# A change to a kernel

A Trainium2 kernel in raw Bass. Each change is traced through the code before it is run; then its result is given, and at the end why.

## The inputs

From the reference program:

~~~python
D_MODEL = 1024
BATCH = 1
SEQ = 1024
DEPTH = 1
DEC_BATCH = 8
DEC_SEQ = 4
PAST_LEN = 256
PAGE_SIZE = 128
W_MIX = D_MODEL
W_A = W_MIX // 4
H_A = 4
DH_A = W_A // H_A
SB_QBLOCK = 128
SB_BIAS_INIT = -6.0
W_B = W_MIX // 4
G_B = 4
DG_B = W_B // G_B
GMLP_CHUNK = 128
W_C = W_MIX // 4
G_C = 4
DG_C = W_C // G_C
POOL_WINDOWS = (2, 4, 8, 16)
POOL_BUF = max(POOL_WINDOWS) - 1
W_D = W_MIX - W_A - W_B - W_C
H_D = 4
DK_D = W_D // H_D
DV_D = W_D // H_D
CONV_K = 4
DELTA_CHUNK = 64
N_MEM = 256
XA_HEADS = 4
XA_DH = D_MODEL // XA_HEADS
N_EXPERTS = 16
N_GROUPS = 4
EXPERTS_PER_GROUP = N_EXPERTS // N_GROUPS
TOP_K = 2
D_EXPERT = 256
ALPHA = (2 * DEPTH) ** 0.25
INIT_BETA = (8 * DEPTH) ** -0.25
LN_EPS = 1e-5
IN_SPLITS = (W_A, W_A, W_A, W_B, W_B, W_C, 3 * W_D, W_D, H_D, H_D)
N_IN = sum(IN_SPLITS)
kernel_name = 'hybrid_sb_gmlp_pool_gdn_moe_step'
~~~

The reference program's inputs, by name, type and shape:

~~~text
x_prompt: float32 [1, 1024, 1024]
x_sample: float32 [8, 4, 1024]
cache_sb_k: float32 [1, 20, 128, 4, 64]
cache_sb_v: float32 [1, 20, 128, 4, 64]
state_pool: float32 [1, 8, 15, 256]
state_conv: float32 [1, 8, 3, 768]
state_delta: float32 [1, 8, 4, 64, 64]
cache_mem_k: float32 [1, 8, 256, 4, 256]
cache_mem_v: float32 [1, 8, 256, 4, 256]
page_table: int32 [8, 2]
mem_prompt: float32 [1, 256, 1024]
ln0_g: float32 [1024]
ln0_b: float32 [1024]
w_in: float32 [1, 1024, 2568]
sb_bias: float32 [1, 4]
gmlp_ln_g: float32 [1, 4, 64]
gmlp_ln_b: float32 [1, 4, 64]
gmlp_ws: float32 [1, 4, 128, 128]
gmlp_bs: float32 [1, 4, 128]
pool_w: float32 [1, 4, 64, 64]
pool_gamma: float32 [1, 256]
conv_w: float32 [1, 4, 768]
dn_a_log: float32 [1, 4]
dn_dt_bias: float32 [1, 4]
dn_norm_g: float32 [1, 64]
w_out: float32 [1, 1024, 1024]
ln1_g: float32 [1, 1024]
ln1_b: float32 [1, 1024]
xa_wq: float32 [1, 1024, 1024]
xa_wk: float32 [1, 1024, 1024]
xa_wv: float32 [1, 1024, 1024]
xa_wo: float32 [1, 1024, 1024]
ln2_g: float32 [1, 1024]
ln2_b: float32 [1, 1024]
w_router: float32 [1024, 16]
router_bias: float32 [16]
ex_wg: float32 [1, 16, 1024, 256]
ex_wu: float32 [1, 16, 1024, 256]
ex_wd: float32 [1, 16, 256, 1024]
ln3_g: float32 [1, 1024]
ln3_b: float32 [1, 1024]
~~~

## The kernel

This version passes the check below. Parts that the changes do not touch are left out, as marked.

~~~python
from contextlib import ExitStack
import numpy as np
import concourse.bass as bass
from concourse import mybir
F32 = mybir.dt.float32
I32 = mybir.dt.int32
R32 = mybir.dt.float32r
ALU = mybir.AluOpType
ACT = mybir.ActivationFunctionType
AX = mybir.AxisListType.X
P = 128
D = 1024
KC = D // P
SEQ = 1024
NT = SEQ // P
DB, DS = 8, 4
NS = DB * DS
TOK = SEQ + NS
TILES = NT + 1
GRP = 3
GT = TOK // GRP
PAGE = 128
NPG = 2
HEADS = 4
# ... lines 25 to 32 left out
MOE_TILES = (2 * TOK - NE) // P + NE
ALPHA = float(2 ** 0.25)
LN_EPS = 1e-5
QA, KA, VA, UB, VB, XC, QKV, ZG, BD = 0, 256, 512, 768, 1024, 1280, 1536, 2304, 2560
# ... lines 37 to 65 left out
def pool_blocks():
# ... lines 67 to 70 left out
    for g, w in enumerate(WINDOWS):
# ... lines 72 to 80 left out
CONST_AT = {k: n * P for n, k in enumerate(CONSTS)}
POOL_AT = {k: n * P for n, k in enumerate(POOL_CONSTS)}
NCONST = len(CONSTS) * P
def route_blocks():
# ... lines 85 to 87 left out
    c = {
# ... lines 89 to 93 left out
        "token": np.where(token < TOK, token, 0),
        "valid": token < TOK,
# ... lines 96 to 102 left out
_INS = ['x_prompt', 'x_sample', 'cache_sb_k', 'cache_sb_v', 'state_pool', 'state_conv', 'state_delta',
        'cache_mem_k', 'cache_mem_v', 'page_table', 'mem_prompt', 'ln0_g', 'ln0_b', 'w_in', 'sb_bias',
# ... lines 105 to 107 left out
_OUTS = [('y_prompt', (1, SEQ, D)), ('y_sample', (DB, DS, D)),
# ... lines 109 to 115 left out
class Chain:
    def __init__(self, eng, sem):
        self.eng, self.sem, self.n = eng, sem, 0
    def __call__(self, ins):
        self.n += 1
        ins.then_inc(self.sem, 1)
        self.eng.wait_ge(self.sem, self.n)
class Ctx:
    pass
def setup(nc, ctx, T, O):
# ... lines 126 to 128 left out
    def sem(name):
        held.append(stack[0].enter_context(nc.semaphore(name)))
        return held[-1]
# ... lines 132 to 140 left out
    c.sem, c.renew_semaphores = sem, renew_semaphores
    c.ps = [ctx.enter_context(nc.psum_tensor(f"bank{b}", [P, 512], F32)) for b in range(8)]
    c.const = ctx.enter_context(nc.sbuf_tensor("const", [P, NCONST], F32))
    c.h = ctx.enter_context(nc.sbuf_tensor("h", [P, TILES, D], F32))
    c.hT = ctx.enter_context(nc.sbuf_tensor("hT", [P, KC, TOK], F32))
    c.small = ctx.enter_context(nc.sbuf_tensor("small", [P, 1024], F32))
    hT_at = nc.sbuf_base - 4 * KC * TOK - 4 * 1024
    AR = 31600
    arena_at = nc.sbuf_base
    c.arena = ctx.enter_context(nc.sbuf_tensor("arena", [P, AR], F32))
    assert nc.sbuf_base == arena_at + 4 * AR, (nc.sbuf_base, arena_at)
    c.at = {}
# ... lines 153 to 157 left out
    def place(**sizes):
        at = sizes.pop("start", 0)
        for k, n in sizes.items():
            assert at + n <= AR, (k, at, n)
            c.at[k] = (at, n)
            at += n
        return at
    def A(k):
        a, n = c.at[k]
        return c.arena[:, a:a + n]
    def rounded(name, key):
        a, n = c.at[key]
        return nc.alloc_sbuf_tensor_at(name, [P, n], R32, offset=arena_at + 4 * a)[:, :]
    c.place, c.A, c.rounded = place, A, rounded
    h_at = hT_at - 4 * TILES * D
    def rounded_in_h(name, at, n):
        return nc.alloc_sbuf_tensor_at(name, [P, n], R32, offset=h_at + 4 * at)[:, :]
    c.rounded_in_h = rounded_in_h
    c.hT_rest = nc.alloc_sbuf_tensor_at("hT_rest", [P, KC * TOK], R32, offset=hT_at)[:, :].rearrange("p (k t) -> p k t", k=KC)
    c.hT_high = nc.alloc_sbuf_tensor_at("hT_high", [P, KC * TOK], R32, offset=hT_at)[:, :].rearrange("p (k t) -> p k t", k=KC)
# ... lines 178 to 211 left out
def stage_entry(c):
    nc, T, O, K = c.nc, c.T, c.O, c.K
    c.free_at = c.place(kT=2 * TOK, vtok=TILES * 256, zT=2 * TOK)
# ... lines 215 to 221 stand in the diff
    vg = c.A("vg").rearrange("p (i n) -> p i n", i=TILES)
    xc = c.A("xc").rearrange("p (i n) -> p i n", i=TILES)
    wt = c.A("wtok").rearrange("p (k n) -> p k n", k=KC)
    ktok = c.A("ktok").rearrange("p (s n) -> p s n", s=2)
    g, b = c.A("lng"), c.A("lnb")
# ... lines 227 to 233 left out
    s = c.sem
    x_in = [s(f"e_x{n}") for n in range(3)]
    h_out = s("e_h")
    w_in, const_in, ln_in = s("e_w"), s("e_const"), s("e_ln")
# ... lines 238 to 242 left out
    w_view = T['w_in'][0].rearrange("(k p) n -> p k n", p=P)
    with nc.Block() as block:
        @block.sync
        def _(sp):
            for i in range(TILES):
                sp.dma_start(h[0:rows(i), i, :], x_tile(T, i)).then_inc(x_in[min(i // 2, 2)], 16)
                if i == 0:
                    sp.dma_start(g, row_bc(T['ln0_g'])).then_inc(ln_in, 16)
                    sp.dma_start(b, row_bc(T['ln0_b'])).then_inc(ln_in, 16)
                if i == 1:
# ... lines 253 to 258 stand in the diff
                sp.wait_ge(kv_out, 2 * i + 2)
                if i < NT:
                    ko = O['sb_k_prompt'][0, 0, i * P:(i + 1) * P].rearrange("t h d -> t (h d)")
                    vo = O['sb_v_prompt'][0, 0, i * P:(i + 1) * P].rearrange("t h d -> t (h d)")
# ... lines 263 to 265 left out
                sp.dma_start(ko, ktok[0:rows(i), i % 2, :]).then_inc(stored[i % 2], 16)
# ... lines 267 to 295 left out
        def _(act):
# ... lines 297 to 301 left out
            def evac(i):
# ... lines 303 to 307 left out
                nc.scalar.copy(ktok[0:r, i % 2, :], ps[2 + 4 * (i % 2)][0:r, 0:256]).then_inc(kv_out, 1)
# ... lines 309 to 339 left out
        def _(pe):
# ... lines 341 to 351 left out
            def project(i):
                r = rows(i)
                pe.wait_ge(hT_ok, 2 * i + 2)
                for bank, col, n, out_sem, free in ((2 + 4 * (i % 2), 0, 512, proj_kv, kv_out),
# ... lines 356 to 362 left out
                    for k in range(KC):
                        last = nc.tensor.matmul(ps[bank][0:r, 0:n], hT[:, k, i * P:i * P + r],
                                                wt[:, k, col:col + n], start=(k == 0), stop=(k == KC - 1))
                    last.then_inc(out_sem, 1)
            def turn_k(i):
# ... lines 368 to 371 left out
                for q in range(2):
                    last = nc.tensor.transpose(ps[5][:, q * r:(q + 1) * r], ktok[0:r, i % 2, q * P:(q + 1) * P],
# ... lines 374 to 376 left out
            pe.wait_ge(w_in, 48)
# ... lines 378 to 384 left out
def stage_features(c):
    nc, T, O, K = c.nc, c.T, c.O, c.K
    KA_ = 5
    c.place(start=c.scratch, ring=2 * KC * P, rhigh=2 * KC * P, glng=256, glnb=256, hTh=KA_ * TOK)
    rview = lambda x: x.rearrange("p (s k n) -> p s k n", s=2, k=KC)
    ring, wlow, whigh = rview(c.A("ring")), rview(c.rounded("f_w_low", "ring")), rview(c.rounded("f_w_high", "rhigh"))
    part = [(c.rounded("f_h_high_a", "hTh").rearrange("p (k t) -> p k t", k=KA_), slice(0, KA_)),
            (c.rounded_in_h("f_h_high_b", 4096, (KC - KA_) * TOK).rearrange("p (k t) -> p k t", k=KC - KA_), slice(KA_, KC))]
# ... lines 393 to 400 left out
    plan = ([(QKV + P * n, qkvT[:, n], "copy") for n in range(6)] + [(ZG + P * n, zT[:, n], "silu") for n in range(2)]
# ... lines 402 to 409 left out
    y = spare[:, 2048:4096].rearrange("p (s t) -> p s t", s=2)
    xs, tail = c.xs, c.tail
    G0 = 4096 + (KC - KA_) * TOK
    c.ws = spare[:, G0:G0 + 512].rearrange("p (g s) -> p g s", g=HEADS)
# ... lines 414 to 420 stand in the diff
    c.gp_in, pw_zero = s("g_load"), s("g_zero")
    cs_in, cw_mm, cw_ok, staged, conv_ok, silu_ok = (s("f_cs"), s("f_cwmm"), s("f_cwok"), s("f_staged"),
                                                            s("f_conv"), s("f_silu"))
    dve_chain, act_chain = s("f_dve"), s("f_act")
    w_view = T['w_in'][0].rearrange("(k p) n -> p k n", p=P)
# ... lines 426 to 429 left out
    with nc.Block() as block:
        @block.sync
        def _(sp):
# ... lines 433 to 439 stand in the diff
                if n == 5:
                    sp.dma_start(c.ws, T['gmlp_ws'][0].rearrange("g t s -> t g s")).then_inc(c.gp_in, 16)
                    sp.dma_start(c.bs[0:1, :], T['gmlp_bs'].rearrange("a g s -> a (g s)")).then_inc(c.gp_in, 16)
# ... lines 443 to 482 left out
        def _(act):
            link = Chain(act, act_chain)
            def conv_silu(n):
                act.wait_ge(conv_ok, n + 1)
                nc.scalar.activation(qkvT[:, n, 0:SEQ], y[:, n % 2, :], ACT.Silu).then_inc(silu_ok, 1)
                nc.scalar.activation(qkvT[:, n, SEQ:TOK].rearrange("p (b t) -> p b t", b=DB), ys[:, n], ACT.Silu).then_inc(silu_ok, 1)
# ... lines 489 to 492 left out
            def round_w(n):
                act.wait_ge(w_in[n % 2], 16 * (n // 2 + 1))
                nc.scalar.copy(whigh[:, n % 2], ring[:, n % 2]).then_inc(wh_ok, 1)
# ... lines 496 to 500 left out
            for n, (_, dst, how) in enumerate(plan):
# ... lines 502 to 527 left out
        def _(dve):
# ... lines 529 to 531 left out
            def low_h(g):
                t = slice(g * GT, (g + 1) * GT)
                for m, (high, ks) in enumerate(part):
                    dve.wait_ge(hh_ok, 2 * g + m + 1)
                    nc.vector.tensor_tensor(hlow[:, ks, t], hT[:, ks, t], high[:, :, t].bitcast(F32), ALU.subtract).then_inc(hl_ok, 1)
            def low_w(n):
                dve.wait_ge(wh_ok, n + 1)
                nc.vector.tensor_tensor(wlow[:, n % 2], ring[:, n % 2], whigh[:, n % 2].bitcast(F32), ALU.subtract).then_inc(wl_ok, 1)
# ... lines 540 to 554 left out
            for n in range(6):
# ... lines 556 to 560 left out
                nc.vector.tensor_copy(xs[:, n, :, 3:7], qkvT[:, n, SEQ:TOK].rearrange("p (b t) -> p b t", b=DB)).then_inc(staged, 1)
                nc.vector.tensor_copy(tail[:, n, :], qkvT[:, n, SEQ - 3:TOK]).then_inc(staged, 1)
# ... lines 563 to 584 left out
def stage_gate_and_pool(c):
    nc, T, O, K = c.nc, c.T, c.O, c.K
    c.place(start=c.scratch, wsT=HEADS * P, wsS=HEADS * NS, bsb=2 * P, bsbS=2 * NS, dT=2 * 256, mix=256, ws4=128)
# ... lines 588 to 595 left out
    c.place(start=c.at["ws4"][0] + 128, bands=len(POOL_CONSTS) * P)
# ... lines 597 to 600 left out
    s = c.sem
# ... lines 602 to 723 left out
def stage_stick_prompt(c):
    nc, K = c.nc, c.K
    c.place(start=c.after_q, qz=2 * 512, bias=512, zb=3 * 512, tmp=2 * 512, sp=3 * 512, att=2 * 512, ssum=3 * 512,
            sb=HEADS)
    def ring(name, n):
        return c.A(name).rearrange("p (s h q) -> p s h q", s=n, h=HEADS)
    qz, zb, tmp, sp_, att, ssum = ring("qz", 2), ring("zb", 3), ring("tmp", 2), ring("sp", 3), ring("att", 2), ring("ssum", 3)
# ... lines 731 to 735 left out
    s = c.sem
# ... lines 737 to 741 left out
    last_of = [max(n for n, x in enumerate(steps) if x[0] == qb) for qb in range(NT)]
    def head4(bank):
        return ps[bank][:, :].rearrange("p (h q) -> p h q", h=HEADS)
    with nc.Block() as block:
        @block.sync
        def _(sp):
# ... lines 748 to 752 left out
            for g in range(DB * NPG):
                page = sp.value_load(ids[0:1, g:g + 1], min_val=0, max_val=n_phys - 1)
                for q, (src, done) in enumerate((('cache_sb_k', c.k_pages_in), ('cache_sb_v', c.v_pages_in))):
# ... lines 756 to 903 left out
def stage_stick_sample(c):
    nc, T, K = c.nc, c.T, c.K
    HQ = HEADS * NS
    c.place(start=c.after_q, kTs=DB * NPG * 256, qzs=HQ, biasS=HQ, sb=HEADS,
# ... lines 908 to 914 left out
    s = c.sem
# ... lines 916 to 922 left out
    with nc.Block() as block:
# ... lines 924 to 927 left out
        def _(pe):
# ... lines 929 to 951 left out
            for pair in range(2):
                last = nc.tensor.matmul(ps[5][0:NS, pair * 64:(pair + 1) * 64], kT[:, pair, SEQ:TOK],
# ... lines 954 to 994 left out
        def _(dve):
# ... lines 996 to 998 left out
            nc.vector.tensor_copy(qzs[0:DH, 0:4:2, :], qT[0:DH, :, SEQ:TOK]).then_inc(q_ok, 1)
            nc.vector.tensor_copy(qzs[DH:P, 1:4:2, :], qT[DH:P, :, SEQ:TOK]).then_inc(q_ok, 1)
# ... lines 1001 to 1028 left out
            for half in range(2):
                q = slice(half * DH, (half + 1) * DH)
                nc.vector.tensor_copy(oT[q, 0:2, SEQ:TOK], ov[q, :, half, :]).then_inc(out_ok, 1)
def stage_delta_inputs(c):
    nc, T, O, K = c.nc, c.T, c.O, c.K
    c.place(start=0, dnorm=1, SQ=2 * TOK)
    c.place(start=c.free_at + 6 * TOK, stp=768, sts=768, rn=3 * GT, rows4=8)
# ... lines 1036 to 1039 left out
    def col():
        return c.new_small(NC).rearrange("p (i h) -> p i h", i=TILES)
    c.beta, c.g, c.log_decay, c.be, c.kgf = col(), col(), col(), col(), col()
    tx, tl = col(), col()
# ... lines 1044 to 1047 left out
    s = c.sem
# ... lines 1049 to 1053 left out
    with nc.Block() as block:
# ... lines 1055 to 1066 left out
        def _(pe):
# ... lines 1068 to 1072 left out
            for q, (a, b) in enumerate((("cum64", "cum4"), ("blk64", "blk4"))):
# ... lines 1074 to 1089 left out
        def _(act):
            link = Chain(act, act_chain)
            nc.scalar.preload_act_table_set(EXPLN)
            for n, (bank, r, dst, w) in enumerate(((1, 3, stp[0:3, 0:512], 512), (2, 3, stp[0:3, 512:768], 256),
# ... lines 1094 to 1153 left out
def stage_delta(c):
    nc, T, O, K = c.nc, c.T, c.O, c.K
    kept = dict(u=256, wT=256, eg=256)
    c.place(start=0, dnorm=1, SQ=2 * TOK, S=2 * P, dS=2 * P, **{f"{k}{u}": n for u in range(2) for k, n in kept.items()})
# ... lines 1158 to 1164 stand in the diff
        return B[k][u].rearrange(h4, h=h)
    odT = c.A("SQ").rearrange("p (c t) -> p c t", c=2)
    S = c.A("S").rearrange("p (c n) -> p c n", c=2)
    dS = c.A("dS").rearrange("p (c n) -> p c n", c=2)
    c.place(start=c.at["kvt0"][0], rsq=2 * TOK, rrn=2 * TOK)
# ... lines 1170 to 1176 stand in the diff
    Sn = c.A("Sn").rearrange("p (h b n) -> p h b n", h=HEADS, b=DB)
    qkvT, zT, oT = c.qkvT, c.zT, c.hT
    ps = c.ps
    LV = {i: ((2, 4, 8, 16, 32) if i < NT else (2,)) for i in range(TILES)}
    groups = [(0, 1), (2, 3), (4, 5), (6, 7), (8,)]
    number, n = {}, 0
    for grp in groups:
# ... lines 1184 to 1188 left out
    s = c.sem
    sx = {k: s("d_" + k) for k in ("zero", "kvt", "kvc", "gcum", "G", "dif", "ddve", "eg", "dexp", "dmask", "kz", "kk", "L",
                                   "intra", "X1", "Xt", "Y1", "Lb", "P", "Pc", "YX", "Y", "scaled", "uw", "uc", "qg",
                                   "vW", "vn", "o", "oc", "S", "dve", "act", "init", "sload", "swS", "swc", "swt",
                                   "svn", "svx", "so", "soc", "sdS", "sSn", "ost", "rs", "rss", "rrn", "rout", "zq", "hin")}
# ... lines 1194 to 1206 left out
    with nc.Block() as block:
        @block.gpsimd
        def _(pool):
            for nm in ("kz", "qz", "kg", "vz"):
                for u in range(2):
# ... lines 1212 to 1217 stand in the diff
                    u = lane(i)
                    pool.wait_ge(sx["dexp"], 2 * i + 2)
                    for q, (nm, m) in enumerate((("DL", low), ("DT", cum))):
# ... lines 1221 to 1232 left out
                        dst = B["Lb"][lane(i)].rearrange("p (s n) -> p s n", s=2)[:, l % 2, :]
                        nc.gpsimd.tensor_tensor(v4(dst, i)[0:r], v4(B["L"][lane(i)], i)[0:r], m, ALU.mult).then_inc(sx["Lb"], 1)
                        pool.wait_ge(sx["Lb"], number[(i, l)])
# ... lines 1236 to 1251 stand in the diff
                    nc.tensor.matmul(bk(i, 0)[:, 0:4 * r], K("ones", r, P), B["gcum"][lane(i)][0:r, 0:4 * r],
                                     start=True, stop=True).then_inc(sx["G"], 1)
                for i in grp:
# ... lines 1255 to 1296 left out
                for i in grp:
                    r = rows(i)
                    pe.wait_ge(sx["scaled"], 4 * i + 4)
# ... lines 1300 to 1304 left out
                    for hd in range(HEADS):
                        q = (hd % 2) * DH
                        last = nc.tensor.matmul(bk(i, 0)[q:q + DH, (hd // 2) * r:(hd // 2 + 1) * r],
                                                B["kbe"][lane(i)][0:r, hd * DH:(hd + 1) * DH], Y[0:r, hd, :],
# ... lines 1309 to 1314 stand in the diff
                        pe.wait_ge(sx["qg"], i + 1)
                        wT, qg = v2(B["wT"][u], i), v2(B["qg"][u], i)
                        vz = V("vz", u)
                        dT = V("DT", u)
                        kg = B["kg"][u].rearrange("p (s n) -> p s n", s=2)
                        for cc in range(2):
                            e = 2 * i + cc
                            if e >= 1:
                                pe.wait_ge(sx["S"], e)
                            for pair in range(2):
                                last = nc.tensor.matmul(bk(i, 0)[:, pair * P:(pair + 1) * P], wT[:, pair, :], S[:, pair, :],
# ... lines 1326 to 1328 left out
                            if e >= 1:
                                pe.wait_ge(sx["oc"], e)
                            out = lambda pair: bk(i, 1)[:, pair * CH:(pair + 1) * CH]
                            for pair in range(2):
                                nc.tensor.matmul(out(pair), S[:, pair, :], qg[:, pair, t], start=(pair == 0), stop=False,
# ... lines 1334 to 1348 left out
                else:
                    i = NT
                    pe.wait_ge(sx["uc"], 2 * i + 2)
# ... lines 1352 to 1354 left out
                    for pair in range(2):
                        for b in range(DB):
                            t = slice(b * DS, (b + 1) * DS)
                            last = nc.tensor.matmul(ps[4][:, pair * NS + b * DS:pair * NS + (b + 1) * DS], SS[:, b, pair, :],
# ... lines 1359 to 1361 left out
                    for pair in range(2):
                        last = nc.tensor.transpose(ps[5][0:NS, pair * P:(pair + 1) * P], wSs[:, pair, :], K("ident"))
# ... lines 1364 to 1366 left out
                    for pair in range(2):
# ... lines 1368 to 1371 left out
                        for b in range(DB):
                            t = slice(b * DS, (b + 1) * DS)
                            last = nc.tensor.matmul(ps[6][:, pair * NS + b * DS:pair * NS + (b + 1) * DS], SS[:, b, pair, :],
                                                    qg[:, pair, t], start=False, stop=(b == DB - 1), skip_group_check=True)
                    last.then_inc(sx["so"], 1)
                    for hd in range(HEADS):
                        bank = (7, 1, 2, 5)[hd]
                        pe.wait_ge(sx["svx"], hd + 1)
                        nc.tensor.matmul(ps[bank][:, :], B["kg"][0][0:NS, (hd // 2) * P:(hd // 2 + 1) * P],
                                         Vx[0:NS, hd].rearrange("p b n -> p (b n)"), start=True, stop=True).then_inc(sx["sdS"], 1)
# ... lines 1382 to 1386 left out
                        pe.wait_ge(sx["rrn"], g + 1)
                    nc.tensor.matmul(bank[:, 0:GT], K("blk64"), c.rsq[:, n, g * GT:(g + 1) * GT], start=True,
                                     stop=True).then_inc(sx["rss"], 1)
        @block.scalar
# ... lines 1391 to 1401 stand in the diff
                    G = v4(bk(i, 0), i)
                    eg = v2(B["eg"][lane(i)], i)
                    for half in range(2):
                        q = slice(half * DH, (half + 1) * DH)
# ... lines 1406 to 1417 left out
                        nc.scalar.copy(B["Pm"][lane(i)][0:r, 0:4 * r], bk(i, 0)[0:r, 0:4 * r]).then_inc(sx["Pc"], 1)
                for i in grp:
                    r = rows(i)
                    act.wait_ge(sx["uw"], i + 1)
# ... lines 1422 to 1427 stand in the diff
                            nc.scalar.copy(odT[:, :, i * P + cc * CH:i * P + (cc + 1) * CH],
                                           bk(i, 1)[:, 0:P].rearrange("p (c t) -> p c t", c=2)).then_inc(sx["oc"], 1)
                else:
                    act.wait_ge(sx["swS"], 1)
                    nc.scalar.copy(wSs, ps[4][:, 0:2 * NS].rearrange("p (c t) -> p c t", c=2)).then_inc(sx["swc"], 1)
                    act.wait_ge(sx["so"], 1)
                    nc.scalar.copy(odT[:, :, SEQ:TOK], ps[6][:, 0:2 * NS].rearrange("p (c t) -> p c t", c=2)).then_inc(sx["oc"], 1)
            act.wait_ge(sx["oc"], 2 * NT + 1)
# ... lines 1436 to 1441 left out
                    link(nc.scalar.activation(t, ps[(0, 3, 4)[g]][:, 0:GT], ACT.Ln, bias=c.eps6, scale=1.0 / DH))
                    nc.scalar.activation(t, t, ACT.Exp, scale=-0.5).then_inc(sx["rrn"], 1)
        @block.vector
# ... lines 1445 to 1456 stand in the diff
                    if i == NT:
                        for nm in ("kz", "qz"):
                            nc.vector.memset(B[nm][0], 0.0).then_inc(sx["zq"], 1)
                        dve.wait_ge(sx["zq"], 2)
                    for nm, ch in (("kz", 2), ("qz", 0)):
                        z = v4(B[nm][u], i)
# ... lines 1463 to 1468 stand in the diff
                    dve.wait_ge(sx["G"], i + 1)
                    gcb = c.log_decay[0:r, i, :].unsqueeze(2).to_broadcast([r, HEADS, r])
                    d = v4(B["gcum"][u], i)[0:r]
# ... lines 1472 to 1475 left out
                for i in grp:
# ... lines 1477 to 1480 left out
                    def by(col):
                        return col[0:r, i, :].unsqueeze(2).to_broadcast([r, HEADS, DH])
                    hd_view = lambda ap: ap.rearrange("p (h d) -> p h d", h=HEADS)
                    nc.vector.tensor_tensor(hd_view(B["vb"][u])[0:r], kv[0:r, 1], by(c.beta), ALU.mult).then_inc(sx["scaled"], 1)
                    nc.vector.tensor_tensor(hd_view(B["kbe"][u])[0:r], kv[0:r, 0], by(c.be), ALU.mult).then_inc(sx["scaled"], 1)
                    kg = B["kg"][u].rearrange("p (s h d) -> p s h d", s=2, h=HEADS)
                    if i < NT:
                        for cc in range(2):
                            q = slice(cc * CH, (cc + 1) * CH)
                            nc.vector.tensor_tensor(kg[q, cc], kv[q, 0], c.kgf[q, i, :].unsqueeze(2).to_broadcast([CH, HEADS, DH]),
                                                    ALU.mult).then_inc(sx["scaled"], 1)
                    else:
                        nc.vector.tensor_tensor(kg[0:r, 0], kv[0:r, 0], by(c.kgf), ALU.mult).then_inc(sx["scaled"], 2)
# ... lines 1494 to 1511 left out
                for l in range(len(LV[grp[0]])):
                    for i in grp:
# ... lines 1514 to 1519 left out
                            dve.wait_ge(sx["X1"], i + 1)
                        nc.vector.tensor_tensor(Y, Y, bk(i, 1)[0:r, 0:4 * r], ALU.subtract).then_inc(sx["Y"], 1)
                        nc.vector.tensor_tensor(X, X, bk(i, 2)[0:r, 0:4 * r], ALU.subtract).then_inc(sx["Y"], 1)
# ... lines 1523 to 1528 stand in the diff
                        eg = v2(B["eg"][u], i)
                        dve.wait_ge(sx["uc"], 2 * i + 2)
                        for cc in range(2):
# ... lines 1532 to 1543 left out
                                                         K("blk64").unsqueeze(1).to_broadcast([P, 2, P]), ALU.mult))
                            for pair in range(2):
                                ins = nc.vector.scalar_tensor_tensor(S[:, pair, :], S[:, pair, :],
                                                                     eg[:, pair, cc * CH + CH - 1:cc * CH + CH], dS[:, pair, :],
# ... lines 1548 to 1556 stand in the diff
                    dve.wait_ge(sx["uc"], 2 * i + 2)
                    for hd in range(HEADS):
                        hh = hd % 2
                        ins = nc.vector.tensor_tensor(V("vz", 0)[0:NS, hd, hh * DH:(hh + 1) * DH],
# ... lines 1561 to 1565 left out
                    for hd in range(HEADS):
                        hh = hd % 2
                        vn = V("vz", 0)[0:NS, hd, hh * DH:(hh + 1) * DH].unsqueeze(1).to_broadcast([NS, DB, DH])
                        nc.vector.tensor_tensor(Vx[0:NS, hd], vn, sel.unsqueeze(2).to_broadcast([NS, DB, DH]),
                                                ALU.mult).then_inc(sx["svx"], 1)
                    eg = v2(B["eg"][0], i)
                    for hd in range(HEADS):
# ... lines 1573 to 1575 left out
                        link(nc.vector.tensor_tensor(Sn[q, hd], SS[q, :, pair, q], gl, ALU.mult))
                        dve.wait_ge(sx["sdS"], hd + 1)
                        bank = (7, 1, 2, 5)[hd]
                        nc.vector.tensor_tensor(Sn[q, hd], ps[bank][q, :].rearrange("p (b n) -> p b n", b=DB), Sn[q, hd],
# ... lines 1580 to 1588 left out
        def _(sp):
            sp.dma_start(c.h[:, 0:NT, :], c.tokens_dram[0:SEQ, :].rearrange("(i p) d -> p i d", p=P)).then_inc(sx["hin"], 16)
            sp.dma_start(c.h[0:NS, NT, :], c.tokens_dram[SEQ:TOK, :]).then_inc(sx["hin"], 16)
            sp.wait_ge(sx["sSn"], 1)
            for hd in range(HEADS):
# ... lines 1594 to 1599 stand in the diff
            for hd in range(HEADS):
                q = slice((hd % 2) * DH, (hd % 2 + 1) * DH)
                sp.wait_ge(sx["ost"], hd + 1)
                sp.dma_start(O['delta_sample'][0, :, hd].rearrange("b k v -> k b v"), Sn[q, hd]).then_inc(sx["soc"], 16)
# ... lines 1604 to 1609 left out
def stage_residual(c, tag, src, weight, gain, shift, split):
    nc, T, O, K = c.nc, c.T, c.O, c.K
    c.place(start=c.res_at, rw=KC * D, rwh=KC * D, rg=D, rb=D)
    c.place(start=c.split_at, sh=2 * D, sl=2 * D)
# ... lines 1614 to 1619 left out
    s = lambda n: c.sem(f"{tag}_{n}")
    w_in = [s(f"w{n}") for n in range(4)]
# ... lines 1622 to 1633 left out
    with nc.Block() as block:
        @block.sync
        def _(sp):
            for n in range(4):
                sp.dma_start(piece(w, n), piece(wv, n)).then_inc(w_in[n], 16)
# ... lines 1639 to 1720 left out
        def _(act):
# ... lines 1722 to 1729 left out
            for n in range(4):
                act.wait_ge(w_in[n], 16)
# ... lines 1732 to 1747 left out
def load_query_chunk(c, sp, n):
    ring = c.A("qring").rearrange("p (s k n) -> p s k n", s=4, k=KC)
    wv = c.T['xa_wq'][0].rearrange("(k p) n -> p k n", p=P)
    sp.dma_start(ring[:, n % 4], wv[:, :, n * P:(n + 1) * P]).then_inc(c.q_in[n % 4], 16)
def stage_memory(c):
    nc, T, O, K = c.nc, c.T, c.O, c.K
    c.place(start=0, KT=KC * NMEM, Vm=2 * D, qXT=KC * TOK)
    c.place(start=4096, Km=2 * D, mem=2 * D, memT=KC * NMEM, halves=3 * KC * 512)
# ... lines 1756 to 1761 left out
    s = lambda n: c.sem(f"m_{n}")
    w_in = [s(f"w{n}") for n in range(3)]
    c.place(start=c.at["halves"][0] + 4096, qring=4 * KC * P, qhigh=4 * KC * P)
# ... lines 1765 to 1767 left out
    with nc.Block() as block:
        @block.sync
        def _(sp):
            sp.dma_start(mem, T['mem_prompt'][0].rearrange("(m p) n -> p m n", p=P)).then_inc(mem_in, 16)
            for n in range(4):
# ... lines 1773 to 1775 left out
                sp.dma_start(w[:, n % 3], src[:, :, (n % 2) * 512:(n % 2 + 1) * 512]).then_inc(w_in[n % 3], 16)
# ... lines 1777 to 1779 left out
            for n, (name, t) in enumerate((('mem_k_prompt', Km), ('mem_v_prompt', Vm))):
# ... lines 1781 to 1784 left out
        def _(pe):
# ... lines 1786 to 1795 left out
            for u in range(8):
                half, m = u // 2, u % 2
                pe.wait_ge(w_in[half % 3], 16 * (half // 3 + 1))
# ... lines 1799 to 1822 left out
def stage_queries(c):
    nc, T = c.nc, c.T
    rview = lambda x: x.rearrange("p (s k n) -> p s k n", s=4, k=KC)
    ring, low, high = rview(c.A("qring")), rview(c.rounded("q_w_low", "qring")), rview(c.rounded("q_w_high", "qhigh"))
# ... lines 1827 to 1829 left out
    s = lambda n: c.sem(f"q_{n}")
    w_in, prod, evac, high_ok, low_ok = c.q_in, s("prod"), s("evac"), s("high"), s("low")
    with nc.Block() as block:
# ... lines 1833 to 1851 left out
        def _(dve):
            for n in range(KC):
                dve.wait_ge(high_ok, n + 1)
                nc.vector.tensor_tensor(low[:, n % 4], ring[:, n % 4], high[:, n % 4].bitcast(F32), ALU.subtract).then_inc(low_ok, 1)
        @block.scalar
        def _(act):
            def round_chunk(n):
                act.wait_ge(w_in[n % 4], 16 * (n // 4 + 1))
                nc.scalar.copy(high[:, n % 4], ring[:, n % 4]).then_inc(high_ok, 1)
# ... lines 1861 to 1868 left out
def stage_cross(c):
    nc, T, O, K = c.nc, c.T, c.O, c.K
    c.place(start=4096 + KC * TOK, xp=2 * D, xpT=D, Kb=2 * 2 * D, KTb=2 * 2 * D, Vb=2 * 2 * D, sS=256, xps=256, xpTs=256)
# ... lines 1872 to 1876 left out
    Vh = c.hT.rearrange("p k t -> p (k t)")[:, 0:8 * D].rearrange("p (s m n) -> p s m n", s=4, m=2)
# ... lines 1878 to 1885 left out
    s = lambda n: c.sem(f"x_{n}")
# ... lines 1887 to 1894 left out
    with nc.Block() as block:
# ... lines 1896 to 1909 left out
        def _(pe):
# ... lines 1911 to 1920 left out
            def sample_scores(b):
                pe.wait_ge(kT_ok, 4 * b + 4)
                for m in range(2):
                    for hd in range(HEADS):
                        at = m * P + b * HEADS * DS + hd * DS
                        for dc in range(2):
                            last = nc.tensor.matmul(ps[7][:, at:at + DS], KTb[:, b % 2, 2 * hd + dc, m * P:(m + 1) * P],
# ... lines 1928 to 1984 left out
            for b in range(DB):
                pe.wait_ge(v_in[b % VS], 16 * (b // VS + 1))
                for k in range(KC):
                    at = b * HEADS * DS + (k // 2) * DS
                    for m in range(2):
                        last = nc.tensor.matmul(ps[6][:, k * NS + b * DS:k * NS + (b + 1) * DS],
                                                Vb[b % VS][:, m, k * P:(k + 1) * P], xpTs[:, m * P + at:m * P + at + DS],
# ... lines 1992 to 2029 left out
        def _(dve):
# ... lines 2031 to 2068 left out
            nc.vector.tensor_copy(qXT[:, :, SEQ:TOK], ps[6][:, 0:KC * NS].rearrange("p (k t) -> p k t", k=KC)).then_inc(x_ok, 1)
def expert_slots(c):
    EW = KC * DE
    c.place(start=0, xw=4 * 3 * EW)
    c.xw = c.A("xw").rearrange("p (s n) -> p s n", s=4)
    c.xw_in = [c.sem(f"x_w{u}") for u in range(4)]
def load_expert(c, sp, e):
    EW = KC * DE
    for q, name in enumerate(('ex_wg', 'ex_wu', 'ex_wd')):
        sp.dma_start(c.xw[:, e % 4, q * EW:(q + 1) * EW], c.T[name][0, e].rearrange("(p k) f -> p (k f)", p=P))\
            .then_inc(c.xw_in[e % 4], 16)
def stage_route(c):
# ... lines 2081 to 2083 left out
    c.place(start=3 * 3 * KC * DE, lT=TOK, sel=TE, sc=TE, cmpa=TE * 4, cmpb=TE * 4,
# ... lines 2085 to 2097 left out
    s = lambda n: c.sem(f"r_{n}")
# ... lines 2099 to 2102 left out
    with nc.Block() as block:
        @block.sync
        def _(sp):
# ... lines 2106 to 2108 left out
            sp.dma_start(c.tokens_dram[SEQ:TOK, :], h[0:NS, NT, :]).then_inc(h_out, 16)
# ... lines 2110 to 2124 left out
            nc.tensor.matmul(ps[1][:, 0:TE], K("before"), c.A("mask"), start=True, stop=False)
# ... lines 2126 to 2144 left out
        def _(dve):
# ... lines 2146 to 2192 left out
            for q, m in enumerate((mask0, mask1)):
# ... lines 2194 to 2219 left out
            for q, m in enumerate((mask0, mask1)):
# ... lines 2221 to 2243 left out
def stage_experts(c):
# ... lines 2245 to 2249 left out
    x = free[:, 0:2 * D].rearrange("p (s d) -> p s d", s=2)
    xT = free[:, 2 * D:4 * D].rearrange("p (s k t) -> p s k t", s=2, k=KC)
    y = free[:, 4 * D:6 * D].rearrange("p (s d) -> p s d", s=2)
    sg = free[:, 6 * D:6 * D + 2 * DE].rearrange("p (s f) -> p s f", s=2)
    hid = free[:, 6 * D + 2 * DE:6 * D + 4 * DE].rearrange("p (s f) -> p s f", s=2)
    hidT = free[:, 6 * D + 4 * DE:6 * D + 6 * DE].rearrange("p (s j t) -> p s j t", s=2, j=2)
    ps, h = c.ps, c.h
    s = lambda n: c.sem(f"x{n}")
# ... lines 2258 to 2262 left out
    x_turned, up, sig, hid_ok, hid_turned, hidT_ok, down, scaled = (
        s("xturned"), s("up"), s("sig"), s("hid"), s("hturned"), s("hidT"), s("down"), s("scaled"))
# ... lines 2265 to 2267 left out
    with nc.Block() as block:
# ... lines 2269 to 2287 left out
        def _(pe):
            def expert(t):
                return pe.value_load(c.tile_expert[0:1, bass.ds(t, 1)], min_val=0, max_val=NE - 1)
            def turn_x(j, u):
                t = j * U + u
                pe.wait_ge(x_in[u % 2], 16 * (j * 2 + u // 2 + 1))
                for q in range(2):
                    if not (isinstance(j, int) and t < 1):
                        pe.wait_ge(xT_ok[q], t)
                    for k in range(4):
                        last = nc.tensor.transpose(ps[XT[q]][:, k * P:(k + 1) * P], x[:, u % 2, slice(4 * q + k, D, KC)],
# ... lines 2299 to 2396 left out
        def _(dve):
# ... lines 2398 to 2403 left out
            def finish(t, j2, u, first):
# ... lines 2405 to 2407 left out
                nc.vector.tensor_copy(y[:, u % 2, 512:D], ps[DNB[1]][:, :]).then_inc(y_ok[1], 1)
# ... lines 2409 to 2415 left out
            nc.vector.tensor_scalar(h[:, 0:NT, :], h[:, 0:NT, :], ALPHA, None, ALU.mult).then_inc(scaled, 1)
            nc.vector.tensor_scalar(h[0:NS, NT, :], h[0:NS, NT, :], ALPHA, None, ALU.mult).then_inc(scaled, 1)
# ... lines 2418 to 2425 left out
def stage_combine(c):
    nc, T, O = c.nc, c.T, c.O
    S = 6
    c.place(start=0, z=S * D, cg=D, cb=D)
    z = c.A("z").rearrange("p (s d) -> p s d", s=S)
    g, b = c.A("cg"), c.A("cb")
    h = c.h
    s = lambda n: c.sem(f"c_{n}")
    z_in = [s(f"z{n}") for n in range(S)]
    ln_in, summed, stats, scaled, gained, normed, stored, dve_chain, act_chain = (
        s("ln"), s("summed"), s("stats"), s("scaled"), s("gained"), s("normed"), s("stored"), s("dve"), s("act"))
    with nc.Block() as block:
# ... lines 2438 to 2447 left out
        def _(gp):
            def gather(n):
                i, q = n // 2, n % 2
                if n >= S:
                    gp.wait_ge(summed, n - S + 1)
                r = rows(i)
                gp.indirect_dma_start(z[0:r, n % S, :], None, c.rows_dram.rearrange("s p d -> (s p) d"),
                                      bass.IndirectOffsetOnAxis(ap=c.slot[0:r, q * TILES + i:q * TILES + i + 1], axis=0))\
                    .then_inc(z_in[n % S], 16)
            for n in range(S):
                gather(n)
            gp.wait_ge(ln_in, 32)
            for i in range(TILES):
                for n in (S + 2 * i, S + 2 * i + 1):
# ... lines 2462 to 2467 left out
        def _(dve):
            link = Chain(dve, dve_chain)
            def sum_up(i):
                r = rows(i)
                for q in range(2):
                    n = 2 * i + q
                    dve.wait_ge(z_in[n % S], 16 * (n // S + 1))
                    if q == 1:
                        dve.wait_ge(summed, n)
                    nc.vector.scalar_tensor_tensor(h[0:r, i, :], z[0:r, n % S, :], c.gate[0:r, q * TILES + i:q * TILES + i + 1],
                                                   h[0:r, i, :], ALU.mult, ALU.add).then_inc(summed, 1)
                dve.wait_ge(summed, 2 * i + 2)
                if i >= 2:
                    dve.wait_ge(scaled, i - 1)
                ln_stats(nc, link, h, i, c.st[:, i % 2, :], c.mv[:, i % 2, :]).then_inc(stats, 1)
            def gain(i):
                r = rows(i)
                dve.wait_ge(scaled, i + 1)
# ... lines 2486 to 2494 left out
        def _(act):
            link = Chain(act, act_chain)
            nc.scalar.preload_act_table_set(EXPLN)
            for i in range(TILES):
# ... lines 2499 to 2504 left out
                nc.scalar.activation(h[0:r, i, :], h[0:r, i, :], ACT.Identity, bias=off[0:r, :], scale=rstd[0:r, :]).then_inc(scaled, 1)
def build(nc, T, O):
    with ExitStack() as ctx:
        c = setup(nc, ctx, T, O)
        c.tokens_dram = nc.dram_tensor("tokens", (TOK, D), F32, kind="Internal").ap()
        c.rows_dram = nc.dram_tensor("expert_rows", (MOE_TILES, P, D), F32, kind="Internal").ap()
# ... lines 2511 to 2519 left out
        c.res_at, c.split_at = 0, 2 * KC * D + 2 * D
        c.place(start=23144, hTl=KC * TOK)
# ... lines 2522 to 2526 left out
        c.res_at, c.split_at = 4096 + KC * TOK, 0
        c.place(start=c.res_at + 2 * KC * D + 2 * D, wr=KC * NE, rbias=NE, tab=NROUTE)
        c.renew_semaphores()
        c.route_in = c.sem("route_in")
# ... lines 2531 to 2555 left out
~~~

## The check

Each version is built for the chip and then run in the instruction-level simulator with its race detector on. The run must end, and the outputs must be finite and agree with the reference within bounds. A version can fail by a data race, a semaphore race, a deadlock, NaN or inf, wrong values, a read of memory that it has not written, or a refusal by the build. The simulator fills memory that was never written with NaN and refuses most reads of bytes that still belong to an earlier tile. The race detector takes semaphore waits and drains, with what follows from them, as order. Queue order serves between TensorE's matmuls and transposes, except in the row-tile case below; on another engine it does not order a compute instruction's write after an earlier compute instruction's read, whatever the distance. It also counts as data races, when nothing orders them, two engines on one PSUM bank and 32-partition quadrant, reads included; two matmuls from different row tiles of one tiling mode into one bank and quadrant; and two Pool instructions in which different Q7 cores both read or both write the same 16 partitions, the cores being counted from each operand's start partition. A wait on an engine's compute instruction covers its earlier compute instructions. Most reads of SBUF or PSUM bytes last written under another tensor's name are refused, padding included.

## Change 1, to the kernel above

~~~diff
--- before.py
+++ after.py
@@ -215,7 +215,8 @@
     c.after_q = c.place(start=c.free_at, qkvT=6 * TOK, qT=2 * TOK)
     at = c.place(start=c.after_q, vg=TILES * 256, xc=TILES * 256, uT=2 * TOK)
     c.place(start=c.free_at, wtok=KC * 1032)
-    c.place(start=at, lng=D, lnb=D, ktok=2 * 256)
+    c.place(start=at, ring=2 * KC * P, lng=D, lnb=D, ktok=2 * 256)
+    c.f_w_in = [c.sem(f"f_w{n}") for n in range(2)]
     c.scratch = at
     kT = c.A("kT").rearrange("p (c t) -> p c t", c=2)
     vtok = c.A("vtok").rearrange("p (i n) -> p i n", i=TILES)
@@ -253,6 +254,9 @@
                     sp.dma_start(wt[:, :, 0:512], w_view[:, :, KA:KA + 512]).then_inc(w_in, 16)
                     sp.dma_start(wt[:, :, 512:1024], w_view[:, :, VB:VB + 512]).then_inc(w_in, 16)
                     sp.dma_start(wt[:, :, 1024:1032], w_view[:, :, BD:BD + 8]).then_inc(w_in, 16)
+            for n in range(2):
+                sp.dma_start(c.A("ring").rearrange("p (s k n) -> p s k n", s=2, k=KC)[:, n],
+                             w_view[:, :, QKV + P * n:QKV + P * (n + 1)]).then_inc(c.f_w_in[n], 16)
             for i in range(TILES):
                 sp.wait_ge(normed, i + 1)
                 sp.dma_start(c.tokens_dram[i * P:i * P + rows(i), :], h[0:rows(i), i, :]).then_inc(h_out, 16)
@@ -414,7 +418,7 @@
     c.bs, c.prev, c.gam = spare[:, G0 + 512:G0 + 1024], spare[:, G0 + 1024:G0 + 1280], spare[:, G0 + 1280:G0 + 1282]
     c.pw = spare[:, G0 + 1282:G0 + 1538].rearrange("p (c s) -> p c s", c=2)
     s = c.sem
-    w_in = [s(f"f_w{n}") for n in range(2)]
+    w_in = c.f_w_in
     hh_ok, hl_ok, wh_ok, wl_ok = s("f_hh"), s("f_hl"), s("f_wh"), s("f_wl")
     ln_in, product, evacuated = s("f_ln"), s("f_prod"), s("f_evac")
     stats, rstd_ok, normed, stored = s("f_stats"), s("f_rstd"), s("f_normed"), s("f_stored")
@@ -433,7 +437,7 @@
             for n, (col, _, _) in enumerate(plan):
                 if n >= 2:
                     sp.wait_ge(product, GRP * (n - 1))
-                sp.dma_start(ring[:, n % 2], w_view[:, :, col:col + P]).then_inc(w_in[n % 2], 16)
+                    sp.dma_start(ring[:, n % 2], w_view[:, :, col:col + P]).then_inc(w_in[n % 2], 16)
                 if n == 1:
                     sp.dma_start(cs[0:24, :], T['state_conv'][0].rearrange("b t n -> (b t) n")).then_inc(cs_in, 16)
                     sp.dma_start(cs[24:28, :], T['conv_w'][0]).then_inc(cs_in, 16)
@@ -1158,7 +1162,7 @@
     lane_sizes = dict(kvt=512, gcum=512, DL=512, DT=512, kz=512, qz=512, L=512, Lb=1024, X=512, Y=512, Pm=512,
                       vb=256, kbe=256, kg=512, qg=256, vz=512)
     sizes = {f"{k}{u}": n for u in range(2) for k, n in lane_sizes.items()}
-    c.place(start=c.free_at + 6 * TOK, **sizes)
+    lanes_end = c.place(start=c.free_at + 6 * TOK, **sizes)
     h4 = "p (h t) -> p h t"
     B = {k: [c.A(f"{k}{u}") for u in range(2)] for k in {**lane_sizes, **kept}}
     def V(k, u, h=HEADS):
@@ -1170,7 +1174,8 @@
     c.rsq = c.A("rsq").rearrange("p (n t) -> p n t", n=2)
     c.rrn = c.A("rrn").rearrange("p (n t) -> p n t", n=2)
     a1 = c.at["kvt1"][0]
-    c.place(start=a1, SS=DB * 2 * P, wSs=2 * NS, Vx=HEADS * 512, Sn=HEADS * 512)
+    c.place(start=lanes_end, SS=DB * 2 * P)
+    c.place(start=a1, wSs=2 * NS, Vx=HEADS * 512, Sn=HEADS * 512)
     SS = c.A("SS").rearrange("p (b c n) -> p b c n", b=DB, c=2)
     wSs = c.A("wSs").rearrange("p (c t) -> p c t", c=2)
     Vx = c.A("Vx").rearrange("p (h b n) -> p h b n", h=HEADS, b=DB)
@@ -1212,6 +1217,8 @@
                     nc.gpsimd.memset(B[nm][u], 0.0).then_inc(sx["zero"], 1)
             nc.gpsimd.memset(c.A("S"), 0.0).then_inc(sx["zero"], 1)
             pool.wait_ge(sx["zero"], 9)
+            nc.gpsimd.memset(c.A("SS"), 0.0).then_inc(sx["sSn"], 1)
+            pool.wait_ge(sx["sSn"], 1)
             for grp in groups:
                 for i in grp:
                     r, (cum, low) = dims(i)
@@ -1236,16 +1243,17 @@
         @block.tensor
         def _(pe):
             pe.wait_ge(sx["zero"], 9)
-            for gi, grp in enumerate(groups):
+            def turn_kv(grp):
                 for i in grp:
                     r = rows(i)
-                    if gi >= 1:
-                        pe.wait_ge(sx["uc"], 2 * (grp[0] - 1))
-                        pe.wait_ge(sx["S"], 2 * grp[0])
-                        pe.wait_ge(sx["oc"], 2 * grp[0])
                     for n in range(4):
                         last = nc.tensor.transpose(bk(i, 3)[0:r, n * P:(n + 1) * P], qkvT[:, 2 + n, tok(i)], K("ident"))
                     last.then_inc(sx["kvt"], 1)
+            turn_kv(groups[0])
+            for gi, grp in enumerate(groups):
+                if gi >= 1:
+                    pe.wait_ge(sx["S"], 2 * grp[0])
+                    pe.wait_ge(sx["oc"], 2 * grp[0])
                 for i in grp:
                     r = rows(i)
                     pe.wait_ge(sx["gcum"], i + 1)
@@ -1309,6 +1317,8 @@
                                                 start=True, stop=True)
                     last.then_inc(sx["uw"], 1)
                 if grp[0] < NT:
+                    pe.wait_ge(sx["uc"], 2 * grp[0] + 4)
+                    turn_kv(groups[gi + 1])
                     for i in grp:
                         u = lane(i)
                         pe.wait_ge(sx["uc"], 2 * i + 2)
@@ -1391,11 +1401,15 @@
         def _(act):
             link = Chain(act, sx["act"])
             nc.scalar.preload_act_table_set(EXPLN)
-            for gi, grp in enumerate(groups):
+            def copy_kv(grp):
                 for i in grp:
                     r = rows(i)
                     act.wait_ge(sx["kvt"], i + 1)
+                    if i >= 2:
+                        act.wait_ge(sx["scaled"], 4 * (i - 1))
                     nc.scalar.copy(B["kvt"][lane(i)][0:r, :], bk(i, 3)[0:r, :]).then_inc(sx["kvc"], 1)
+            copy_kv(groups[0])
+            for gi, grp in enumerate(groups):
                 for i in grp:
                     r, _ = dims(i)
                     act.wait_ge(sx["ddve"], 2 * i + 2)
@@ -1422,6 +1436,7 @@
                     nc.scalar.copy(B["u"][lane(i)][0:r, :], bk(i, 3)[0:r, 0:256]).then_inc(sx["uc"], 1)
                     nc.scalar.copy(B["wT"][lane(i)][:, 0:2 * r], bk(i, 0)[:, 0:2 * r]).then_inc(sx["uc"], 1)
                 if grp[0] < NT:
+                    copy_kv(groups[gi + 1])
                     for i in grp:
                         for cc in range(2):
                             act.wait_ge(sx["o"], 2 * i + cc + 1)
@@ -1445,12 +1460,10 @@
         def _(dve):
             link = Chain(dve, sx["dve"])
             dve.wait_ge(sx["zero"], 9)
-            for gi, grp in enumerate(groups):
+            def prepare(grp):
                 for i in grp:
                     r, (cum, low) = dims(i)
                     u = lane(i)
-                    if gi >= 1:
-                        dve.wait_ge(sx["o"], 2 * grp[0])
                     gb = c.g[0:r, i, :].unsqueeze(2).to_broadcast([r, HEADS, r])
                     nc.vector.tensor_tensor(v4(B["gcum"][u], i)[0:r], cum.unsqueeze(1).to_broadcast([r, HEADS, r]), gb,
                                             ALU.mult).then_inc(sx["gcum"], 1)
@@ -1463,6 +1476,10 @@
                         for half in range(2):
                             q = slice(half * DH, (half + 1) * DH)
                             nc.vector.tensor_copy(z[q, half:4:2, :], qkvT[q, ch:ch + 2, tok(i)]).then_inc(sx["kz"], 1)
+            prepare(groups[0])
+            for gi, grp in enumerate(groups):
+                if gi >= 1:
+                    dve.wait_ge(sx["o"], 2 * grp[0])
                 for i in grp:
                     r = rows(i)
                     u = lane(i)
@@ -1523,6 +1540,7 @@
                         if l + 1 < len(LV[i]):
                             dve.wait_ge(sx["Y"], 2 * number[(i, l)])
                 if grp[0] < NT:
+                    prepare(groups[gi + 1])
                     for i in grp:
                         u = lane(i)
                         r = P
@@ -1548,9 +1566,6 @@
                                                                      ALU.mult, ALU.add)
                                 link(ins) if pair == 0 else ins.then_inc(sx["S"], 1)
                             dve.wait_ge(sx["S"], e + 1)
-                    if grp[0] == NT - 2:
-                        dve.wait_ge(sx["o"], 2 * NT)
-                        nc.vector.memset(c.A("SS"), 0.0).then_inc(sx["sSn"], 1)
                 else:
                     i = NT
                     dve.wait_ge(sx["swt"], 1)
@@ -1594,6 +1609,7 @@
                 q = slice((hd % 2) * DH, (hd % 2 + 1) * DH)
                 for b in range(DB):
                     sp.dma_start(SS[q, b, hd // 2, q], T['state_delta'][0, b, hd]).then_inc(sx["sload"], 16)
+            sp.wait_ge(sx["S"], 2 * NT)
             for hd in range(HEADS):
                 q = slice((hd % 2) * DH, (hd % 2 + 1) * DH)
                 sp.dma_start(O['delta_prompt'][0, 0, hd], S[q, hd // 2, q]).then_inc(sx["soc"], 16)
~~~

### Trace

1. The diff, hunk by hunk.
- Entry places `ring` at `at`, moving `lng`, `lnb`, `ktok` up, and makes `c.f_w_in`.
- Entry's sync queue loads weight chunks 0 and 1 into `ring`.
- Features takes `w_in = c.f_w_in` and loads only for n >= 2.
- Delta: `lanes_end` is kept, `SS` moves there, and `wSs`, `Vx`, `Sn` slide down from `a1`.
- Pool zeroes `SS` and raises `sSn`; DVE's memset goes, with its wait on `o` for 2*NT.
- PE: `turn_kv` runs a group ahead, into `bk(i, 3)`.
- ACT: `copy_kv` runs a group ahead, with a `scaled` wait.
- DVE: `prepare` (`gcum`, `kz`, `qz`) runs a group ahead; the `o` wait moves after it.
- SP: a wait on `S` for 2*NT before storing `delta_prompt`.

2. Entry space, in floats. TOK = 1056, so `free_at` = 2112 + 2304 + 2112 = 6528, `after_q` = 6528 + 6336 + 2112 = 14976, and `at` = 14976 + 2304 + 2304 + 2112 = 21696. `ring` takes 21696..23744, `lng`/`lnb` end at 25792, `ktok` at 26304, under 31600. `wtok` ends at 6528 + 8256 = 14784 and misses it.

3. Does features find `ring` at the same bytes? It places `start=c.scratch, ring=2 * KC * P`, and `c.scratch = at`, so 21696 again. The DMA writes under the arena's name, and `round_w` reads `ring`, also `c.A("ring")`. No other printed name of entry covers those bytes. `f_w_low` overlays them but is written only by `low_w`, after `wh_ok`.

4. Semaphore values: chunk 0 gives `f_w_in[0]` = 16; `round_w(0)` waits 16*(0+1). Chunk 2 waits `product` >= 3, then raises it to 32; `round_w(2)` waits 32. Chunk 1 likewise uses the other semaphore. The body of `build` between the two stages is left out, so a renewal of semaphores there cannot be seen. The copies wait on the loads' own full count, so the transfers may cross the stage boundary safely.

5. Delta space. One lane is 7*512 + 1024 + 3*512 + 256 + 256 + 512 + 256 + 512 = 7936. Two lanes from 12864 end at 28736; `SS` is 2048, ending at 30784. The limit of 31600 leaves 816 floats, 3264 bytes. The placement asserts hold. No printed tensor of delta lies above 28736, and what earlier stages kept there (`hTh`) belongs to features.

6. `SS` initialisation: the pool memset covers all of it, so no unwritten or foreign-named bytes remain. SP waits `sSn` >= 1 before the state loads, which raise `sload`; the printed lines do not show PE's wait on `sload`. The memset is an SBUF write on Pool, which is legal; each core keeps its own 16 partitions.

7. `wSs` 20800..20864, `Vx` ..22912, `Sn` ..24960 now cover `kvt1`, `gcum1`, `DL1`, `DT1`, `kz1`, `qz1`, `L1` and part of `Lb1`. Does tile 7 still read these? `DT1` is PE's operand for `o`; DVE keeps `dve.wait_ge(sx["o"], 2 * grp[0])` = 16 for the last group, before `Vx` and `Sn`. `kvt1` was last read for `scaled` of tile 7; PE waits 4*7+4 = 32 before `uw`, and ACT writes `wSs` only after `swS`, further down the same chain. Tile 8 uses lane 0, as the sample code's index 0 shows. These reuses are ordered.

8. PE early transposes. In group (0,1) PE waits `uc` >= 4, two per tile, then writes bank 3 of tiles 2 and 3. The reader of bank 3 is ACT's `u` copy, which `uc` covers. For (6,7) the wait is 16, and tile 8 goes into its lane's bank 3. The printed recurrence writes `bk(i, 0)` for vW and `bk(i, 1)` for `o`; the bank of the dS product is in left-out lines. Were it bank 3, the early transposes would be overwritten, but nothing printed puts it there; the solve's bank 2 is free by then.

9. The waits removed from the transposes, `S` and `oc` for 2*grp[0], stand again before the G matmul into `bk(i, 0)`. `S` there follows DVE's consumption of vW; `oc` follows ACT's read of bank 1.

10. ACT `copy_kv`: tile 2 waits `scaled` >= 4 and tile 3 waits 8; tile 8 waits 28, the total through tile 6. Each tile adds four, the sample's kg adding 2. So `kvt[lane]` is overwritten only after its previous reader. Bank 3's next writer, the next u product, sits behind PE's `scaled` wait; `scaled` is DVE work on `kvt`. The DVE wait on `kvc` itself is left out.

11. DVE `prepare` without `o`. Which readers can still hold the old buffers? `kz` and `qz` feed the kk and intra products, distinct from the recurrence's operands `wT`, `S`, `qg`, `vz`, `DT`, `kg`. DVE must consume those products before the Y solve ends, though those lines are left out. `gcum` is read by PE for G (DVE waited `G`), and by DVE for DL and DT before `dexp`; masks made from it feed L and the masked intra. So the overwrite follows its readers through that chain. For tile 8 the two memsets hit lane 0's `kz`, `qz`, then `zq` >= 2 is awaited before the copies.

12. Do `DT`, `eg`, `qg` get overwritten too early? Pool waits `dexp`, ACT waits `ddve`, and `ddve` comes from DVE after its moved `o` wait. DVE's last use of `eg` is before that in its own stream, closed by `dve.wait_ge(sx["S"], e + 1)`.

13. Deadlock: ACT's `uc` precedes `copy_kv`, PE's `turn_kv` needs only `uc`, ACT then needs only `kvt` and an older `scaled`. `prepare` waits on nothing but its own `zq`. Recurrence o/S/oc follow on all three. `turn_kv(groups[gi + 1])` is guarded by `grp[0] < NT`, so gi stops at 3. No cycle appears.

14. `delta_prompt`: each (i, cc) raises `S` once through pair 1, 16 in all, matching `2 * NT`. SP's state loads precede that wait and depend only on Pool, so nothing circular arises.

15. Weighing: no printed line gives a fault. The riskiest new access is the transposes into bank 3 during the previous group's tail; `pe.wait_ge(sx["uc"], 2 * grp[0] + 4)` closes it against the printed reader. Residual doubt lies in the unseen dS bank and semaphore renewal. The forecast is that the version will pass.

Verdict before the run: it passes the check (chance of passing: 81 in 100).

### Result

The version passed the check.

## Why change 1 passed

A near version failed with a data race:

~~~text
RaceCondition: Single-core race (core 0)
WRITE(arena) without proper synchronization with prior op READ(arena) that updates d_soc to 16, but this WRITE only waited on d_soc >= 0. The prior op is SDMA packets on HWDGE queue of SP (qSPDynamicHW) engines 0,1,2,3,4,5,6,7,8,9,10,11,12,13,14,15 (#160 on engine 0).
Prior Instruction I-7061 :  SP DMACopy out=[dt.float32@out_delta_prompt_dram_set:[[64, 64], [1, 64]]] in=[dt.float32@arena_set+2113:[[31600, 64], [1, 64]]] queue=qSPDynamicHW mode=Copy oob_is_err=True cce_op=AluOpType.bypass single_packet=False ant_dge_precooked=False  update:S[d_soc]+=16
[cut]
~~~

From that version to this one:

~~~diff
--- before.py
+++ after.py
@@ -1610,4 +1610,5 @@
                 for b in range(DB):
                     sp.dma_start(SS[q, b, hd // 2, q], T['state_delta'][0, b, hd]).then_inc(sx["sload"], 16)
+            sp.wait_ge(sx["S"], 2 * NT)
             for hd in range(HEADS):
                 q = slice((hd % 2) * DH, (hd % 2 + 1) * DH)
~~~

The delicate place is the store of `S` to `delta_prompt`. In the kernel before change 1, the DVE's `SS` memset raised `sSn` after its last `dve.wait_ge(sx["S"], e + 1)`. SP's `sp.wait_ge(sx["sSn"], 1)` therefore also covered every update of `S`, since the check counts a wait on an engine's compute instruction as covering its earlier compute instructions.

Change 1 moves that memset to Pool, before Pool's group loop. `sSn` then says only that Pool's zeroing, `S` and `SS` included, is done, so the state loads may start early and nothing in them waits for the recurrence. `sp.wait_ge(sx["S"], 2 * NT)` restores the order: 8 tiles with two `cc` trips raise `S` 16 times, and 2 * NT is 16.

The near version differs by that line alone. Its message names the read as I-7061, an SP DMA into `out_delta_prompt` from `arena` at 2113. `S` starts there: `dnorm` takes 1 and `SQ` 2112. The writer is cut off. It is likely a DVE update of `S`, since Pool's zeroing is already covered by `sSn`. The message says that this write waited only on `d_soc >= 0`. The deciding rule comes from the message: a write must be ordered after an earlier DMA's read. Whether the near version stores stale values is not shown.

On a chip. No chip run of this version is shown, and a pass in the simulator leaves that open.

The trace in hindsight. The forecast was right. Step 14 decided it: 16 increments of `S` match `2 * NT`, and the loads before that wait depend only on Pool. It did not say why the wait became necessary. Step 1 listed the memset's departure with its `o` wait, but no step noted that `sSn` had also carried the completion of `S` to SP. Step 15 ranked the bank 3 transposes as riskiest, while the near run failed at the store.

Steps 4, 6, 8, 10, 11 and 12 lean in part on left-out lines: semaphore renewal, PE's `sload` wait, the dS bank, the `kvc` wait, the consumers of `kz`, `qz` and `gcum`, and the writer of `qg`. The pass settles these for the simulator's check only.

To carry over. When an initialisation moves to another engine or earlier in a kernel, list everything that the old increment implied for each waiter, and check that a later DMA read which relied on it has its own wait for the last write.
